# A change to a kernel

A Trainium2 kernel in Tile. Each change is traced through the code before it is run; then its result is given, and at the end why.

## The inputs

From the reference program:

~~~python
D_MODEL = 1024
BATCH = 1
SEQ = 256
DEPTH = 2
GRID_W = 64
CTX_LEN = 256
N_EVEN = (DEPTH + 1) // 2
N_ODD = DEPTH // 2
N_MOD = 6
EPS = 1e-6
NEG_BIG = -1e9
LB_MIN = 1e-30
HG_WIDTH = D_MODEL // 2
HG_HEAD_DIM = 128
HG_HEADS = HG_WIDTH // HG_HEAD_DIM
HG_CHUNK = 64
RG_WIDTH = D_MODEL - HG_WIDTH
RG_BLOCKS = 8
RG_BLOCK = RG_WIDTH // RG_BLOCKS
RG_CONV = 4
RG_C = 8.0
EVEN_SPLITS = (HG_WIDTH, HG_WIDTH, HG_WIDTH, HG_WIDTH, HG_WIDTH, RG_WIDTH, RG_WIDTH)
EVEN_IN = 5 * HG_WIDTH + 2 * RG_WIDTH
NA_HEADS = 16
NA_HEAD_DIM = D_MODEL // NA_HEADS
NA_KR = 8
NA_KC = 16
NA_QB = 16
NA_CB = NA_QB + NA_KC
D_FF = 2816
N_EXPERTS = 8
TOP_K = 2
D_FF_EXPERT = 2816
kernel_name = "hybrid_hgrn2_rglru_natten_moe_dit"
_drawn_inputs = setup_inputs
def setup_inputs(seed: int = 0) -> dict:
    key = jax.random.key(seed)
    keys = iter(jax.random.split(key, 40))
    f32 = jnp.float32
    D = D_MODEL
    def nrm(shape, scale):
        return jax.random.normal(next(keys), shape, f32) * scale
    def gain(shape):
        return 1.0 + nrm(shape, 0.1)
    a0 = jax.random.uniform(next(keys), (N_EVEN, 2, RG_WIDTH), f32, 0.9, 0.999)
    p0 = a0 ** (1.0 / RG_C)
    return {
        "x": nrm((BATCH, SEQ, D), 1.0),
        "c": nrm((BATCH, D), 1.0),
        "ctx": nrm((BATCH, CTX_LEN, D), 1.0),
        "c_ctx": nrm((D,), 1.0),
        "w_mod": nrm((DEPTH, D, N_MOD * D), 0.5 * D ** -0.5),
        "b_mod": nrm((DEPTH, N_MOD * D), 0.05),
        "norm_mix_g": gain((DEPTH, D)),
        "norm_ffn_g": gain((DEPTH, D)),
        "ev_w_in": nrm((N_EVEN, D, EVEN_IN), D ** -0.5),
        "ev_w_out": nrm((N_EVEN, D, D), D ** -0.5),
        "hg_lb_logits": nrm((N_EVEN, 2, HG_WIDTH), 1.0),
        "hg_onorm_g": gain((N_EVEN, HG_WIDTH)),
        "rg_conv_w": nrm((N_EVEN, RG_CONV, RG_WIDTH), RG_CONV ** -0.5),
        "rg_conv_b": nrm((N_EVEN, RG_WIDTH), 0.1),
        "rg_wa": nrm((N_EVEN, 2, RG_BLOCKS, RG_BLOCK, RG_BLOCK), RG_BLOCK ** -0.5),
        "rg_ba": nrm((N_EVEN, 2, RG_WIDTH), 0.1),
        "rg_wx": nrm((N_EVEN, 2, RG_BLOCKS, RG_BLOCK, RG_BLOCK), RG_BLOCK ** -0.5),
        "rg_bx": nrm((N_EVEN, 2, RG_WIDTH), 0.1),
        "rg_lambda": jnp.log(p0) - jnp.log1p(-p0),
        "na_w_qkv": nrm((N_ODD, D, 3 * D), D ** -0.5),
        "na_w_o": nrm((N_ODD, D, D), D ** -0.5),
        "na_q_g": gain((N_ODD, NA_HEAD_DIM)),
        "na_k_g": gain((N_ODD, NA_HEAD_DIM)),
        "na_rpb": nrm((N_ODD, NA_HEADS, 2 * NA_KR - 1, 2 * NA_KC - 1), 0.5),
        "ffn_w1": nrm((N_EVEN, D, D_FF), D ** -0.5),
        "ffn_w3": nrm((N_EVEN, D, D_FF), D ** -0.5),
        "ffn_w2": nrm((N_EVEN, D_FF, D), D_FF ** -0.5),
        "moe_router": nrm((N_ODD, D, N_EXPERTS), D ** -0.5),
        "moe_w1": nrm((N_ODD, N_EXPERTS, D, D_FF_EXPERT), D ** -0.5),
        "moe_w3": nrm((N_ODD, N_EXPERTS, D, D_FF_EXPERT), D ** -0.5),
        "moe_w2": nrm((N_ODD, N_EXPERTS, D_FF_EXPERT, D), D_FF_EXPERT ** -0.5),
    }
def setup_inputs(seed=0):
    import zlib
    import numpy as np
    out = dict(_drawn_inputs(seed))
    spreads = {}
    factors = {'hg_onorm_g': 3.46,
     'rg_ba': 4.349,
     'rg_bx': 3.129,
     'na_q_g': 7.579,
     'na_k_g': 8.0,
     'na_rpb': 4.793}
    for name, (base, spread) in spreads.items():
        noise = np.random.default_rng([zlib.crc32(name.encode()), seed]).standard_normal(out[name].shape)
        drawn = base * np.exp(spread * noise) if base else spread * noise
        out[name] = jnp.asarray(drawn.astype(out[name].dtype))
    for name, factor in factors.items():
        out[name] = (out[name] * factor).astype(out[name].dtype)
    return out
~~~

## The kernel

This version passes the check below. Parts that the changes do not touch are left out, as marked.

~~~python
from collections import deque
from contextlib import ExitStack, contextmanager
import numpy as np
import concourse.bass as bass
import concourse.tile as tile
from concourse import mybir
F32 = mybir.dt.float32
F32R = mybir.dt.float32r
I32 = mybir.dt.int32
U32 = mybir.dt.uint32
U8 = mybir.dt.uint8
AF = mybir.ActivationFunctionType
# ... lines 13 to 15 left out
D = 1024
KT = D // 128
NTOK = 512
NL = 256
# ... lines 20 to 22 left out
NE = 8
CAP = 96
EBLOCKS = [512, 512, 384]
RING = 4
NHI = 6
RING2 = 5
AHEAD = 150
# ... lines 30 to 35 stand in the diff
def _vec_layout():
    off = 0
    for name, n in (("c", 16), ("bm0", 48), ("bm1", 32), ("gm0", 8), ("gf0", 8), ("gm1", 8), ("lbl", 8), ("onorm", 4),
                    ("convw", 16), ("convb", 4), ("ba", 8), ("bx", 8), ("lam", 8), ("qg", 1), ("kg", 1),
                    ("invd", 1), ("invh", 1), ("eps", 1), ("sel", 2)):
# ... lines 41 to 44 left out
def sub(ap, off, dims):
    return bass.AP(tensor=ap.tensor, offset=ap.offset + off, ap=[ap.ap[0]] + [list(d) for d in dims])
def body(tc, A, out):
# ... lines 48 to 50 left out
    def sb(name, side="left"):
        return tc.tile_pool(name=name, bufs=1, side=side, reuse_waits="tile")
    const = ctx.enter_context(sb("const"))
    ring = ctx.enter_context(tc.tile_pool(name="ring", bufs=RING))
    wp = ctx.enter_context(tc.tile_pool(name="wp", bufs=NHI))
    banks = {}
    def psum_phase(**bufs):
        if "x" in banks:
            banks["x"].close()
        banks.clear()
        banks["x"] = x = ExitStack()
        banks["pool"] = x.enter_context(tc.tile_pool(name="ps", bufs=1, space=PSUM, reuse_waits="tile"))
        banks["bufs"] = bufs
    def ps(tag, n=512):
        t = banks["pool"].tile([128, 512], F32, name="ps_" + tag, tag=tag, bufs=banks["bufs"][tag])
        return t[:, :n] if n != 512 else t
    psum_phase(mm=4, hg=2, md=1, x=1)
    vec = const.tile([128, NVEC], F32, name="vec")
    sp.dma_start(vec, A["vec"])
    def V(name, a=0, n=None):
        o, m = _VEC[name]
        return vec[:, o + a:o + a + (m if n is None else n)]
    ident = const.tile([128, 128], F32, name="ident")
    sp.dma_start(ident, A["ident"])
    hT = A["hT"].rearrange("(k p) t -> p k t", p=128)
# ... lines 76 to 82 stand in the diff
    def chunk(src):
        turns.append(turns.pop(0))
        n, c = src.shape[1:]
        if turns[-1] is not wp:
            raw = turns[-1].tile([128, 2048], F32, name="raw", tag="raw")
            v = raw[:, :n * c].rearrange("p (n c) -> p n c", n=n)
# ... lines 89 to 91 left out
        for i, tag in ((0, "whi"), (n // 2, "wlo")):
            raw = wp.tile([128, 1024], F32, name=tag, tag=tag)[:, :n // 2 * c].rearrange("p (n c) -> p n c", c=c)
            sp.dma_start(raw, src[:, i:i + n // 2, :])
            v += [raw[:, k, :] for k in range(n // 2)]
        return v
    def halves(v):
        k, c = v.shape[1:]
        hi = wp.tile([128, 1024], F32R, name="whi", tag="whi")[:, :k * c].rearrange("p (k c) -> p k c", k=k)
        lo = wp.tile([128, 1024], F32R, name="wlo", tag="wlo")[:, :k * c].rearrange("p (k c) -> p k c", k=k)
        with tc.high_priority(offset=AHEAD if len(turns) == 1 else AHEAD2):
            latest[:] = act.copy(hi, v), dve.tensor_tensor(lo, v, hi.bitcast(F32), op=OP.subtract)
        return hi, lo
    latest = []
    @contextmanager
    def behind(*ops):
        with ExitStack() as x:
            for op in ops or latest:
                x.enter_context(tc.issue_after(op.ins))
            yield
    def weights(src, kt, cols, by):
        v = stream(src, kt, cols)
        if by == "k":
            return [halves(v[:, i * kt // 2:(i + 1) * kt // 2, :]) for i in range(2)]
        return [halves(v[:, :, i * cols // 2:(i + 1) * cols // 2]) for i in range(2)]
    def mm3(o, sh, sl, mh, ml, start, stop):
        pe.matmul(o, sh, mh, start=start, stop=False)
        pe.matmul(o, sh, ml, start=False, stop=False)
        pe.matmul(o, sl, mh, start=False, stop=stop)
    def split(hi, lo, src):
        return act.copy(hi, src), dve.tensor_tensor(lo, src, hi.bitcast(F32), op=OP.subtract)
    modp = ctx.enter_context(tc.tile_pool(name="modp", bufs=2))
    cond = const.tile([128, KT, 32], F32, name="cond")
    dve.memset(cond, 0.0)
    csig = cond[:, :, 0:2]
    cv = V("c").rearrange("p (k c) -> p k c", c=2)
# ... lines 127 to 137 stand in the diff
    def mod_finish():
        while pending:
            layer, blk, row = pending.pop()
            if by_feature(layer, blk):
                q = ps("x")
                for i in range(4):
                    pe.transpose(q[:, 128 * i:128 * i + 128], row[:, 128 * i:128 * i + 128], ident)
                m = modc[layer][:, 4 * blk:4 * blk + 4, :]
                dve.tensor_reduce(m, q.rearrange("p (a g b) -> p a b g", a=4, g=4)[:, :, 0:2, :], axis=AX.X, op=OP.add)
                dve.tensor_tensor(m, m, V("bm%d" % layer, 4 * blk, 4)[:, :, None].to_broadcast([128, 4, 2]), op=OP.add)
            else:
                p = ps("x")
                pe.matmul(p, selr, row[0], start=True, stop=False)
                pe.matmul(p, selr, row[1], start=False, stop=True)
                r = {2: gt1r, 4: GF, 5: gt2r}[blk // 2][:, 512 * (blk % 2):512 * (blk % 2) + 512]
# ... lines 153 to 171 stand in the diff
        if background and next(background[0], background) is background:
            background.pop(0)
    def finish():
        while background:
            step()
    def gain_cols(name, layer, which, gname):
        g = const.tile([128, KT, 2], F32, name=name)
        dve.scalar_tensor_tensor(g, modc[layer][:, 8 * which:8 * which + 8, :], 1.0,
                                 V(gname)[:, :, None].to_broadcast([128, KT, 2]), op0=OP.add, op1=OP.mult)
        return g
    def rstd_rows(acc, inv_n, n=4):
        cp = ps("hg", n)
        for j in range(n):
            pe.matmul(cp[:, j:j + 1], acc[:, 128 * j:128 * j + 128], inv_n, start=True, stop=True)
        r = rsqrt(cp, n, 1.0, modp)
        bp = ps("hg", 128 * n)
        for j in range(n):
            pe.matmul(bp[:, 128 * j:128 * j + 128], r[:, j:j + 1].to_broadcast([128, 128]), ident,
                      start=True, stop=True)
        return bp
    def rsqrt(x, n, scale, tp):
        v, y, b = (tp.tile([128, n], F32, name=f"rsq{i}", tag=f"rsq{i}_{n}", bufs=2) for i in range(3))
        dve.tensor_scalar(v, x, scale, EPS, op0=OP.mult, op1=OP.add)
        dve.tensor_scalar(y.bitcast(I32), v.bitcast(I32), -0.5, 1597463007.0, op0=OP.mult, op1=OP.add)
        for _ in range(3):
            dve.tensor_tensor(b, y, y, op=OP.mult)
            dve.scalar_tensor_tensor(b, b, -0.5, v, op0=OP.mult, op1=OP.mult)
# ... lines 199 to 207 stand in the diff
            else:
# ... lines 209 to 214 stand in the diff
        for k in ks:
            u = tp.tile([128, NL], F32, name="u", tag="u", bufs=4)
            shift = modc[layer][:, 8 * which_shift + k, 1 - s:2 - s]
            dve.scalar_tensor_tensor(u, h[:, k, c], G[:, k, 1 - s:2 - s], rstd, op0=OP.mult, op1=OP.mult)
            act.activation(uhi[:, k, c], u, AF.Identity, bias=shift)
            dve.scalar_tensor_tensor(ulo[:, k, c], u, shift, uhi[:, k, c].bitcast(F32), op0=OP.add, op1=OP.subtract)
    def norm_T(tp, *a):
        with tc.high_priority():
            for s in range(2):
                modulate(tp, a[0], stream_rstd(tp, a[0], s), s, range(KT), *a[1:])
    upx = ExitStack()
    up = upx.enter_context(sb("up"))
    Uhi = up.tile([128, KT, NTOK], F32R, name="Uhi", tag="Uhi")
    Ulo = up.tile([128, KT, NTOK], F32R, name="Ulo", tag="Ulo")
    w_in = A["w_in"]
    with sb("n0") as tp:
# ... lines 231 to 242 stand in the diff
            for k in range(4 * kk, 4 * kk + 4):
# ... lines 244 to 250 stand in the diff
            pp = [ps("mm"), ps("mm")]
            for n, s in ((NL, 0), (NL, 1)) if m == streams else ((NTOK, 0),):
                t = slice(n * s, n * s + n)
                for i, (hi, lo) in enumerate(w2):
                    for n_, k in enumerate(order):
                        mm3(pp[i][:, t], hi[:, k, :], lo[:, k, :], Uhi[:, k, t], Ulo[:, k, t], n_ == 0, n_ == KT - 1)
                    use(m + i, pp[i], t)
            step()
    def proj_N(w, col, tiles, use, n=2):
        for half in range(n):
            w2 = weights(w[:, col + 256 * half:col + 256 * half + 256], KT, 256, "k")
            for t in tiles:
                p = ps("mm", 256)
                tt = slice(128 * t, 128 * t + 128)
                for k in range(KT):
                    hi, lo = (x[:, k % 4, :] for x in w2[k // 4])
                    pe.matmul(p, Uhi[:, k, tt], hi, start=k == 0, stop=False)
                    pe.matmul(p, Uhi[:, k, tt], lo, start=False, stop=False)
                    pe.matmul(p, Ulo[:, k, tt], hi, start=False, stop=k == KT - 1)
                use(t, half, p)
# ... lines 271 to 277 left out
    with sb("mk", "right") as kp:
        xor = kp.tile([128, 128], F32, name="xor")
        ge = kp.tile([128, 8, 128], U8, name="ge")
        sp.dma_start(xor, A["xor"])
# ... lines 282 to 288 left out
    lam = V("lam")
# ... lines 290 to 307 left out
    RA = []
    def rglru(i, p):
        j = i % 2
        if j == 0:
            RA.append(rgp.tile([128, 2, 2, NTOK], F32, name="ra", tag="ra"))
        ra = RA[-1]
        bd = rgp.tile([128, 2, 2, 128], F32, name="bd", tag="bd")
        sp.dma_start(bd, A["rg_bd"][i])
        xp = rgp.tile([128, 2, 259], F32, name="xp", tag="xp")
        pool.memset(xp[:, :, 0:2], 0.0)
        pool.memset(xp[:, :, 258:259], 0.0)
        act.copy(xp[:, :, 2:258], p.rearrange("p (s t) -> p s t", s=2))
        xf = rgp.tile([128, NTOK], F32, name="xc", tag="xc", bufs=2)
        xc = xf.rearrange("p (s t) -> p s t", s=2)
        act.activation(xc, xp[:, :, 0:256], AF.Identity, bias=V("convb", i, 1), scale=V("convw", 4 * i, 1))
        for t in range(1, 4):
            dve.scalar_tensor_tensor(xc, xp[:, :, t:t + 256], V("convw", 4 * i + t, 1), xc, op0=OP.mult, op1=OP.add)
        for d in range(2):
            for g, (dst, bias) in enumerate(((ra, "ba"), (RI, "bx"))):
                q = ps("md")
                pe.matmul(q, bd[:, g, d, :], xf, start=True, stop=True)
                act.activation(dst[:, j, d, :], q, AF.Sigmoid, bias=V(bias, 4 * d + i, 1))
            dve.tensor_scalar(ra[:, j, d, :], ra[:, j, d, :], lsp[:, 4 * d + i:4 * d + i + 1], None, op0=OP.mult)
        dve.tensor_tensor(RI[:, j], RI[:, j], xf[:, None, :].to_broadcast([128, 2, NTOK]), op=OP.mult)
        if j == 0:
            return
        act.activation(RT, ra, AF.Tanh, scale=-1.0)
        act.activation(ra, ra, AF.Exp)
        dve.tensor_scalar(RT, RT, 0.0, None, op0=OP.max)
        for j in range(2):
            a2 = rgp.tile([128, 2, NTOK], F32, name="a2", tag="a2")
            act.activation(a2, ra[:, j], AF.Square)
            dve.scalar_tensor_tensor(RT[:, j], a2, 1.0, RT[:, j], op0=OP.add, op1=OP.mult)
        act.activation(RT, RT, AF.Sqrt)
        for j in range(2):
            r, gx, o = ra[:, j], RI[:, j], RG[:, i - 1 + j, :]
            dve.tensor_tensor(gx, gx, RT[:, j], op=OP.mult)
            dve.tensor_tensor_scan(o, r[:, 0, :], gx[:, 0, :], 0.0, op0=OP.mult, op1=OP.add)
            hb = rgp.tile([128, 2, NTOK], F32, name="a2", tag="a2")[:, 0, :]
            for s in range(2):
                e = [(-1, 256)]
                m = 256 * s + 255
# ... lines 350 to 362 stand in the diff
    SO = sop.tile([128, 4, NTOK], F32, name="SO")
    lbt = [const.tile([128, 8], F32, name=f"lbt{i}") for i in range(2)]
    dve.tensor_tensor(lbt[0], V("lbl"), V("lbl"), op=OP.subtract)
    act.activation(lbt[0], lbt[0], AF.Exp)
# ... lines 367 to 390 left out
    def take_v(t, half, p):
        act.copy(Vn[:, t, 256 * half:256 * half + 256], p)
    def hgrn(m):
        with tc.high_priority(offset=HG):
            hgrn_(m)
    def hgrn_(m):
# ... lines 397 to 407 left out
        act.copy(diag, p.rearrange("p (i t) -> p i t", i=4))
        T, n, l = F, NTOK, 1
        q0, k0 = Q[:, 0, :], K[:, 0, :]
        while l < 256:
            nb = NTOK // (2 * l)
            if l < 128:
                Km = hgp.tile([128, NTOK], F32, name="Km", tag="Km", bufs=2)
                act.copy(Km.rearrange("p (a b c) -> p a b c", b=2, c=l), sub(k0, 0, [(2 * l, nb), (NTOK + l, 2), (1, l)]))
# ... lines 416 to 484 left out
    acc = sop.tile([128, NTOK], F32, name="sqacc")
    with tc.high_priority():
# ... lines 487 to 493 left out
        rstd = rstd_rows(acc, V("invh"))
# ... lines 495 to 526 left out
    Uhi, Ulo = Mhi, Mlo
# ... lines 528 to 543 left out
    Uhi = up.tile([128, KT, NTOK], F32R, name="Uhi", tag="Uhi")
    Ulo = up.tile([128, KT, NTOK], F32R, name="Ulo", tag="Ulo")
# ... lines 546 to 548 left out
    held = []
    for f0, fn in FBLOCKS:
# ... lines 551 to 570 left out
        for c0 in range(0, D, D if last else 512):
            parts = []
            for nf, hh, hl, f0 in held:
                nc_ = 2048 // nf
# ... lines 575 to 581 left out
                    p = ps("mm")
# ... lines 583 to 591 left out
        held = []
# ... lines 593 to 596 left out
    Uhi = up.tile([128, KT, NTOK], F32R, name="Uhi", tag="Uhi")
    Ulo = up.tile([128, KT, NTOK], F32R, name="Ulo", tag="Ulo")
    norm_T(nrm, H, G3, 1, 0, Uhi, Ulo)
    background.append(mod((1, 8), (1, 9), (1, 10), (1, 11)))
    for _ in range(2):
        step()
    for t in range(2):
        for g in range(2):
            p = ps("md")
            for i in range(4):
                pe.transpose(p[:, 128 * i:128 * i + 128], H[:, 4 * g + i, 256 + 128 * t:384 + 128 * t], ident)
            act.copy(HN[:, t, 512 * g:512 * g + 512], p)
# ... lines 609 to 612 left out
    QT = atp.tile([128, KT, NL], F32, name="QT")
    qkx = ExitStack()
    qp = qkx.enter_context(sb("qkp"))
    def qk_part(col, tiles, done):
        nt, t0 = len(tiles), tiles[0]
        for c in range(0, D, 256):
            raw = qp.tile([128, nt, 256], F32, name="raw", tag="raw", bufs=3)
            ssq = qp.tile([128, nt, 4], F32, name="ssq", tag="ssq", bufs=2)
            def use(t, half, p):
                act.copy(raw[:, t - t0, :], p)
                sq = qp.tile([128, 256], F32, name="sqh", tag="sqh", bufs=2)
                act.activation(sq, p, AF.Square)
                dve.tensor_reduce(ssq[:, t - t0, :], sq.rearrange("p (h d) -> p h d", h=4), axis=AX.X, op=OP.add)
            proj_N(A["w_qkv"], col + c, tiles, use, 1)
            r = rsqrt(ssq.rearrange("p t h -> p (t h)"), 4 * nt, 1.0 / 64, qp)
            x = raw.rearrange("p t (h d) -> p (t h) d", h=4)
# ... lines 629 to 631 left out
            later.append((raw, nt, c // 128, done))
# ... lines 633 to 635 left out
    def turn_qk():
        raw, nt, k, done = later.pop(0)
        for t in range(0, nt, 2):
            p = ps("hg")
            for i in range(4):
                pe.transpose(p[:, 128 * i:128 * i + 128], raw[:, t + i % 2, 128 * (i // 2):128 * (i // 2) + 128], ident)
            done(t, k, p.rearrange("p (k t) -> p k t", k=2))
    def put_k(t, k, p):
        act.activation(kT[:, k:k + 2, 128 * t:128 * t + 256], p, AF.Copy, scale=V("kg"))
# ... lines 645 to 647 left out
    dve.tensor_scalar(qgs, V("qg"), 64 ** -0.5, None, op0=OP.mult)
    VN = atp.tile([128, 4, D], F32, name="VN")
    qk_part(D, range(4), put_k)
    qk_part(0, (2, 3), put_q)
    def put_v(t, half, p, c4):
        act.copy(VN[:, t, 512 * c4 + 256 * half:512 * c4 + 256 * half + 256], p)
    def v_part(c4):
        proj_N(A["w_qkv"], 2 * D + 512 * c4, range(4), lambda t, half, p: put_v(t, half, p, c4))
    v_part(0)
    turn_qk()
    qkx.close()
# ... lines 659 to 665 stand in the diff
        sp.dma_start(bias, A["bias"][2 * k:2 * k + 2, :, t].rearrange("h p c -> p h c"))
        S = [ps(tag), ps(tag)]
        for b, s in enumerate(S):
            r = slice(64 * b, 64 * b + 64)
            pe.matmul(s, QT[r, k, 128 * t:128 * t + 128], kT[r, k, :], start=True, stop=True)
        for b, s in enumerate(S):
            dve.tensor_tensor(s[:, 256:512], s[:, 256:512], bias[:, b], op=OP.add)
            st = smp.tile([128, 3], F32, name="st", tag="st", bufs=6)
            dve.tensor_reduce(st[:, 0:1], s, axis=AX.X, op=OP.max, negate=True)
            E[2 * k + b, t] = e = smp.tile([128, NTOK], F32, name="e", tag="e", bufs=EB)
# ... lines 676 to 678 left out
    finish()
    for g in range(2):
        c = slice(512 * g, 512 * g + 512)
        t = modp.tile([128, 512], F32, name="grow", tag="modrow")
        sp.dma_start(t, A["gf1"][:, c].to_broadcast([128, 512]))
# ... lines 684 to 688 left out
    wr = rowa.tile([128, KT, NE], F32, name="wr")
    sp.dma_start(wr, A["router"].rearrange("(k p) e -> p k e", p=128))
    X0 = mo.tile([128, KT, CAP], F32, name="X0")
# ... lines 692 to 698 left out
    dve.memset(ones, 1.0)
    ptx = ExitStack()
    ptp = ptx.enter_context(sb("ptp", "right"))
    aox = ExitStack()
    aop = aox.enter_context(sb("aop"))
# ... lines 704 to 733 stand in the diff
    dve.tensor_reduce(shs, shw.rearrange("p k e -> p e k"), axis=AX.X, op=OP.add)
    shl = const.tile([128, NE], F32, name="shl")
    p = ps("x", NE)
    pe.matmul(p, ones, shs, start=True, stop=True)
    dve.tensor_copy(shl, p)
# ... lines 739 to 745 stand in the diff
    UN = rt.tile([128, 2, D], F32, name="UN")
    sel = const.tile([128, 2, NE], F32, name="selr")
    mx = const.tile([128, 2, 8], F32, name="mx")
    oh = const.tile([128, 2, 2, NE], F32, name="oh")
    lg = rt.tile([128, 2, NE], F32, name="lg")
    prod = [ps("py", NE) for _ in range(2)]
    def logits(t, g):
# ... lines 753 to 756 left out
        act.copy(UT, p)
# ... lines 758 to 760 left out
    units = [(e, j) for e in range(NE) for j in range(len(EBLOCKS))]
    c0s = [0, 4, 8]
    def chunks():
        def up(e, j):
            for k in range(KT):
                yield A["moe_u%d" % j][e, k]
        yield from up(*units[0])
        for n, (e, j) in enumerate(units):
            if n + 1 < len(units):
                yield from up(*units[n + 1])
            for c in range(c0s[j], c0s[j] + EBLOCKS[j] // 128):
                yield A["moe_d"][e, c]
    coming, split_ahead, chores = chunks(), deque(), deque()
    def prefetch(n):
        while len(split_ahead) < n:
            c = next(coming, None)
            if c is None:
                break
            split_ahead.append(chunk(c))
    for g in range(2):
        wo = sum((weights(A["w_o"][512 * kk:512 * kk + 512, 512 * g:512 * g + 512], 4, 512, "k") for kk in range(2)), [])
        if g:
            prefetch(2)
        for t in range(2):
            p = ps("mm")
            tt = slice(128 * t, 128 * t + 128)
            for k in range(KT):
                hi, lo = (x[:, k % 2, :] for x in wo[k // 2])
                pe.matmul(p, Ahi[:, k, tt], hi, start=k == 0, stop=False)
                pe.matmul(p, Ahi[:, k, tt], lo, start=False, stop=False)
                pe.matmul(p, Alo[:, k, tt], hi, start=False, stop=k == KT - 1)
            c = slice(512 * g, 512 * g + 512)
            with tc.high_priority():
                tmp = modp.tile([128, 512], F32, name="tmp", tag="modrow")
# ... lines 795 to 801 left out
    UNh = mo2.tile([128, 2, D], F32R, name="UNh")
    UNl = mo2.tile([128, 2, D], F32R, name="UNl")
    DO = {}
    gate = mo2.tile([128, 2, NE], F32, name="gate")
    pos = mo2.tile([128, 2, NE], F32, name="pos")
# ... lines 807 to 813 stand in the diff
        dve.tensor_tensor(DO[e2][:, t], iot[:, None, :CAP].to_broadcast([128, 2, CAP]),
                          pos[:, t, e2:e2 + 2, None].to_broadcast([128, 2, CAP]), op=OP.is_equal)
    def route(t):
        s = rt.tile([128, 1], F32, name="s1", tag="s1", bufs=2)
# ... lines 818 to 821 left out
        mf = rt.tile([128, 2], F32, name="mf", tag="mf", bufs=2)
        dve.max(mx[:, t, :], lg[:, t, :])
        dve.max_index(mi, mx[:, t, :], lg[:, t, :])
        dve.tensor_scalar(mf, mi[:, 0:2], 1.0, None, op0=OP.add)
# ... lines 826 to 832 stand in the diff
        dve.tensor_tensor(pos[:, t, :], p, sel[:, t, :], op=OP.mult)
        place(t, 0)
        return r
    placed = []
# ... lines 837 to 840 left out
    prefetch(LOOK)
# ... lines 842 to 845 left out
    X = {0: X0}
    def fill(e, k, v):
        placed[:] = [act.activation(X[e][:, k, :], v, AF.Identity, bias=shc[:, k:k + 1])]
    with tc.high_priority():
        first = [ps("py") for _ in range(2)]
        for t in range(2):
            for k in range(KT):
                pe.matmul(first[k // 4][:, CAP * (k % 4):CAP * (k % 4) + CAP], UN[:, t, 128 * k:128 * k + 128],
                          DO[0][:, t, 0, :].bitcast(F32), start=t == 0 and k % 4 == 0, stop=t == 1 and k % 4 == 3)
        for k in range(KT):
            fill(0, k, first[k // 4][:, CAP * (k % 4):CAP * (k % 4) + CAP])
    with behind(*placed):
        for t in range(2):
            split(UNh[:, t], UNl[:, t], UN[:, t])
    def gates():
# ... lines 861 to 869 left out
        p = ps("x", NE)
        for t in range(2):
            pe.matmul(p, ones, sel[:, t, :], start=t == 0, stop=t == 1)
        dve.tensor_copy(cnt[:, 0:NE], p)
        dve.tensor_reduce(cnt[:, NE:NE + 1], p, axis=AX.X, op=OP.max)
# ... lines 875 to 877 left out
    ex = ctx.enter_context(tc.tile_pool(name="ex", bufs=2, side="right", reuse_waits="tile"))
    HT, HIDDEN, PY = {}, {}, {}
    gt2x = ex.tile([128, 512], F32, name="gt2x", bufs=1)
    for b in range(2):
        r = slice(64 * b, 64 * b + 64)
        act.copy(gt2x[r, :], gt2r[r, 512 * b:512 * b + 512])
    def gather(e2):
        both = (e2, e2 + 1) if e2 else (1,)
        if e2:
            for t in range(2):
                place(t, e2)
                yield
        for e in both:
            X[e] = ex.tile([128, KT, CAP], F32, name="X", tag="X") if e % 3 else mo.tile([128, KT, CAP], F32, name="X0")
        for g in range(0, KT, 2):
            p = ps("x", 4 * CAP)
            for k in range(g, g + 2):
                v = p[:, 2 * CAP * (k - g):2 * CAP * (k - g) + 2 * CAP]
                for t in range(2):
                    for n, u in enumerate((UNh, UNl)):
                        pe.matmul(v, u[:, t, 128 * k:128 * k + 128], DO[e2][:, t].rearrange("p e c -> p (e c)"),
                                  start=k == g and t + n == 0, stop=k > g and t + n == 2)
            yield
            for k in range(g, g + 2):
                for e in both:
                    at = 2 * CAP * (k - g) + CAP * (e % 2)
                    fill(e, k, p[:, at:at + CAP])
            yield
    def chore():
        while chores:
# ... lines 908 to 930 stand in the diff
        act.activation(s[1][64:128, :fn], p[2][0:64, :], AF.Silu)
        dve.tensor_tensor(h[0][:, :fn], s[0][:, :fn], p[1], op=OP.mult)
        dve.tensor_tensor(h[1][0:64, :fn], s[1][64:128, :fn], p[2][64:128, :], op=OP.mult)
        HIDDEN[e, j] = h
    def turn(e, j):
        nc_ = EBLOCKS[j] // 128
        h = HIDDEN.pop((e, j))
# ... lines 938 to 944 stand in the diff
                pe.transpose(sub(p, at, [(CAP, 2), (1, 64)]), h[0][:, f], ident)
                pe.transpose(sub(p, at + 64, [(CAP, 2), (1, 32)]), h[1][0:64, f], ident[0:64, 0:64])
            (act.copy if c0 else dve.tensor_copy)(hT_[:, c0:c0 + n, :].rearrange("p c t -> p (c t)"), p)
        HT[e, j] = hT_
# ... lines 949 to 954 stand in the diff
            w = next_weights()
# ... lines 956 to 966 stand in the diff
            p = ps("x", NL)
            for t in range(2):
                n = 64 // (1 + i)
                o = DO[e - e % 2][:, t, e % 2, 64 * i:64 * i + n].bitcast(F32)
                for r in range(0, 128, n):
                    pe.matmul(p[r:r + n, 128 * t:128 * t + 128], o, ident, start=t == 0, stop=t == 1, tile_position=(0, r))
            act.copy(d, p)
            yield
        Y = []
        for b in range(3):
            y = modp.tile([128, 512], F32, name="y", tag="modrow")
            dve.tensor_tensor(y, PY[e][b], gt2r[:, 512 * b:512 * b + 512] if b < 2 else gt2x, op=OP.mult)
            Y.append([ex.tile([128, 512], F32R, name=n, tag=n, bufs=3) for n in ("Yh", "Yl")])
            split(*Y[b], y)
            yield
        for g in range(2):
            c = slice(512 * g, 512 * g + 512)
            r = slice(64 * g, 64 * g + 64)
            for t in range(2):
# ... lines 986 to 992 left out
                if e == NE - 1:
                    sp.dma_start(out[128 * t:128 * t + 128, c], HN[:, t, c])
                yield
    w13(0, 0)
    for n, (e, j) in enumerate(units):
        if j == 0 and (e == 0 or e % 2 and e + 1 < NE):
            chores.append(gather(e + e % 2))
# ... lines 1000 to 1002 left out
        if j == len(EBLOCKS) - 1:
            chores.append(scatter(e))
    for _ in chores.popleft():
        pass
    def overflow(e, at):
# ... lines 1008 to 1014 stand in the diff
        act.copy(T2, p)
        for k in range(KT):
            p = ps("x", 128)
            for i, u in enumerate((UNh, UNl)):
# ... lines 1019 to 1022 left out
        py = [ps("py"), ps("py")]
        for j, fn in enumerate(EBLOCKS):
            for a in range(2):
                pp = [ps("mm", fn) for _ in range(2)]
                for k in range(KT):
                    w = chunk(A["moe_u%d" % j][e, k])
                    for i in range(2):
                        pe.matmul(pp[i], X2[:, k, :], w[2 * i + a], start=k == 0, stop=k == KT - 1)
# ... lines 1031 to 1037 stand in the diff
                act.copy(hT2[:, :fn], p)
                for c in range(fn // 128):
                    w = chunk(A["moe_d"][e, c0s[j] + c])
                    for g in range(2):
                        pe.matmul(py[g], hT2[:, 128 * c:128 * c + 128], w[a][:, 512 * g:512 * g + 512],
                                  start=j + a + c == 0, stop=j == 2 and a == 1 and c == fn // 128 - 1)
        Y = [ex.tile([128, 512], F32, name="Y", tag="hN0", bufs=2) for _ in range(2)]
        for g in range(2):
            act.copy(Y[g], py[g])
        for t in range(2):
            for g in range(2):
# ... lines 1049 to 1051 left out
                tmp = modp.tile([128, 512], F32, name="tmp2", tag="modrow")
                dve.scalar_tensor_tensor(tmp, p, gate[:, t, e:e + 1], gt2r[:, c], op0=OP.mult, op1=OP.mult)
                dve.tensor_tensor(HN[:, t, c], HN[:, t, c], tmp, op=OP.add)
    most = nc.values_load(cnt[0:1, NE:NE + 1], min_val=0, max_val=NL)
    with tc.If(most > CAP):
        for e in range(NE):
            n = nc.values_load(cnt[0:1, e:e + 1], min_val=0, max_val=NL)
            for at in range(CAP, NL, 128):
                with tc.If(n > at):
# ... lines 1061 to 1065 left out
def bias_table(rpb):
    q, k = np.arange(NL)[:, None], np.arange(NL)[None, :]
# ... lines 1068 to 1070 left out
    return np.where(inside, t, np.float32(-1e9)).reshape(NA_HEADS, 2, 128, NL).transpose(0, 2, 1, 3)
def layout(I):
# ... lines 1073 to 1078 left out
    per = {
# ... lines 1080 to 1091 left out
        "invd": np.full((128, 1), 1.0 / D, f), "invh": np.full((128, 1), 1.0 / 512, f),
# ... lines 1093 to 1115 left out
    for j, fn in enumerate(EBLOCKS):
# ... lines 1117 to 1120 left out
def kernel(**inputs):
# ... lines 1122 to 1124 left out
    arrays, A = {}, {}
    for name, a in layout({k: np.asarray(v) for k, v in inputs.items()}).items():
        arrays[f"in_{name}"] = a
        A[name] = nc.dram_tensor(f"in_{name}", a.shape, mybir.dt.from_np(a.dtype), kind="ExternalInput").ap()
# ... lines 1129 to 1133 left out
~~~

## The check

Each version is built for the chip and then run in the instruction-level simulator with its race detector on. The run must end, and the outputs must be finite and agree with the reference within bounds. A version can fail by a data race, a semaphore race, a deadlock, NaN or inf, wrong values, a read of memory that it has not written, or a refusal by the build. The simulator fills memory that was never written with NaN and refuses most reads of bytes that still belong to an earlier tile. Tile gives a tile its slot at its first write; tiles of one tag take their slots in the order in which the code first writes them, while other ready work may be reordered; a deadlock over slots is found when the kernel is built. The race detector takes semaphore waits and drains, with what follows from them, as order. Queue order serves between TensorE's matmuls and transposes, except in the row-tile case below; on another engine it does not order a compute instruction's write after an earlier compute instruction's read, whatever the distance. It also counts as data races, when nothing orders them, two engines on one PSUM bank and 32-partition quadrant, reads included; two matmuls from different row tiles of one tiling mode into one bank and quadrant; and two Pool instructions in which different Q7 cores both read or both write the same 16 partitions, the cores being counted from each operand's start partition. A wait on an engine's compute instruction covers its earlier compute instructions. Most reads of SBUF or PSUM bytes last written under another tensor's name are refused, padding included.

## Change 1, to the kernel above

~~~diff
--- before.py
+++ after.py
@@ -30,6 +30,7 @@
 AHEAD2 = 50
 HG = 300
 LOOK = 12
+SLOTS = RING + RING2 + NHI - 1
 EPS = 1e-6
 FBLOCKS = [(0, 512), (512, 512), (1024, 512), (1536, 512), (2048, 512), (2560, 256)]
 _VEC = {}
@@ -76,7 +77,7 @@
     turns = [ring]
     def stream(src, kt, cols):
         turns.append(turns.pop(0))
-        raw = turns[-1].tile([128, 2048], F32, name="raw", tag="raw")
+        raw = turns[-1].tile([128, 2048], F32, name="raw", tag="raw", bufs=RING if len(turns) == 2 else None)
         v = raw[:, :kt * cols].rearrange("p (k c) -> p k c", k=kt)
         sp.dma_start(v, src.rearrange("(k p) c -> p k c", p=128))
         return v
@@ -127,11 +128,14 @@
     act.activation(csig, cv, AF.Sigmoid)
     dve.tensor_tensor(csig, csig, cv, op=OP.mult)
     modc = [const.tile([128, 48, 2], F32, name=f"modc{i}") for i in range(2)]
-    def mod_half(p, layer, blk, half):
-        w = stream(A["w_mod"][layer, 512 * half:512 * half + 512, 512 * blk:512 * blk + 512], 4, 512)
-        for j in range(4):
-            pe.matmul(p[32 * j:32 * j + 32, :], cond[:, 4 * half + j, :], w[:, j, :],
-                      start=half == 0, stop=half == 1, tile_position=(0, 32 * j))
+    def mod_load(layer, blk):
+        return [stream(A["w_mod"][layer, 512 * half:512 * half + 512, 512 * blk:512 * blk + 512], 4, 512)
+                for half in range(2)]
+    def mod_products(p, ww):
+        for half, w in enumerate(ww):
+            for j in range(4):
+                pe.matmul(p[32 * j:32 * j + 32, :], cond[:, 4 * half + j, :], w[:, j, :],
+                          start=half == 0, stop=half == 1, tile_position=(0, 32 * j))
     pending = []
     def by_feature(layer, blk):
         return layer == 0 or blk < 4 or blk in (6, 7)
@@ -153,19 +157,19 @@
                 dve.tensor_tensor(r, r, p, op=OP.add)
     def mod(*blks):
         for layer, blk in blks:
+            ww = mod_load(layer, blk)
+            yield
             p = ps("md" if "md" in banks["bufs"] else "mm")
-            for half in range(2):
-                mod_half(p, layer, blk, half)
-                if half:
-                    mod_finish()
-                    if by_feature(layer, blk):
-                        row = modp.tile([128, 512], F32, name="modrow", tag="modrow")
-                        act.copy(row, p)
-                    else:
-                        row = [modp.tile([128, 512], F32R, name="modrow", tag="modrow") for _ in range(2)]
-                        split(*row, p)
-                    pending.append((layer, blk, row))
-                yield
+            mod_products(p, ww)
+            mod_finish()
+            if by_feature(layer, blk):
+                row = modp.tile([128, 512], F32, name="modrow", tag="modrow")
+                act.copy(row, p)
+            else:
+                row = [modp.tile([128, 512], F32R, name="modrow", tag="modrow") for _ in range(2)]
+                split(*row, p)
+            pending.append((layer, blk, row))
+            yield
         mod_finish()
     background = []
     def step():
@@ -199,9 +203,8 @@
             latest_y[:] = [dve.scalar_tensor_tensor(y, b, 1.5, y, op0=OP.add, op1=OP.mult)]
         return y
     latest_y = []
-    def stream_rstd(tp, h, s):
+    def squares(tp, h, s, acc):
         c = slice(256 * s, 256 * s + 256)
-        acc = tp.tile([128, NL], F32, name="sqacc", tag="sqacc", bufs=2)
         for k in range(KT):
             if k == 0:
                 act.activation(acc, h[:, k, c], AF.Square)
@@ -209,6 +212,9 @@
                 sq = tp.tile([128, NL], F32, name="sq", tag="sq", bufs=2)
                 act.activation(sq, h[:, k, c], AF.Square)
                 dve.tensor_tensor(acc, acc, sq, op=OP.add)
+    def stream_rstd(tp, h, s):
+        acc = tp.tile([128, NL], F32, name="sqacc", tag="sqacc", bufs=2)
+        squares(tp, h, s, acc)
         return rstd_rows(acc, V("invd"), 2)
     def modulate(tp, h, rstd, s, ks, G, layer, which_shift, uhi, ulo):
         c = slice(256 * s, 256 * s + 256)
@@ -231,12 +237,28 @@
         H0 = tp.tile([128, KT, NTOK], F32, name="H0")
         for s in range(2):
             sp.dma_start(H0[:, :, NL * s:NL * s + NL], hT[:, :, NL * s:NL * s + NL])
-        rstd = [stream_rstd(tp, H0, s) for s in range(2)]
+        turns.append(tp)
+        early = {blk: mod_load(0, blk) for blk in (2, 0)}
+        acc = tp.tile([128, NTOK], F32, name="sqacc")
+        for s in range(2):
+            squares(tp, H0, s, acc[:, 256 * s:256 * s + 256])
         G = const.tile([128, KT, 2], F32, name="G0")
         first = []
+        def early_products(blk):
+            p = ps("md")
+            mod_products(p, early[blk])
+            mod_finish()
+            row = modp.tile([128, 512], F32, name="modrow", tag="modrow")
+            act.copy(row, p)
+            pending.append((0, blk, row))
         for kk in range(2):
-            background.append(mod((0, 2 + kk), (0, kk)))
-            finish()
+            early_products(2 + kk)
+            if kk == 0:
+                bp = rstd_rows(acc, V("invd"))
+                rstd = [bp[:, 256 * s:256 * s + 256] for s in range(2)]
+                wfirst = [stream(w_in[:, 2560 + 256 * m:2816 + 256 * m], KT, 256) for m in range(2)]
+            early_products(kk)
+            mod_finish()
             g = slice(4 * kk, 4 * kk + 4)
             dve.scalar_tensor_tensor(G[:, g], modc[0][:, 8 + 4 * kk:12 + 4 * kk, :], 1.0,
                                      V("gm0")[:, g, None].to_broadcast([128, 4, 2]), op0=OP.add, op1=OP.mult)
@@ -244,7 +266,13 @@
                 for s in range(2):
                     modulate(tp, H0, rstd[s], s, [k], G, 0, 0, Uhi, Ulo)
             if kk == 0:
-                first = sum((weights(w_in[:, 2560 + 256 * m:2816 + 256 * m], KT, 256, "c") for m in range(2)), [])
+                early.update((blk, mod_load(0, blk)) for blk in (3, 1))
+                first = [halves(v[:, :, 128 * i:128 * i + 128]) for v in wfirst for i in range(2)]
+                first = [(ps("mm"), hi, lo) for hi, lo in first]
+            for p, hi, lo in first if kk == 0 else ():
+                for k in range(4):
+                    mm3(p, hi[:, k, :], lo[:, k, :], Uhi[:, k, :], Ulo[:, k, :], k == 0, False)
+        turns[:] = [ring]
     def proj_T(w, col, ntile, use, order=range(KT), streams=None):
         for m in range(0, ntile, 2):
             w2 = weights(w[:, col + 128 * m:col + 128 * m + 256], KT, 256, "c")
@@ -350,13 +378,10 @@
                 dve.tensor_tensor_scan(sub(hb, m, e), sub(r[:, 1, :], m, e), sub(gx[:, 1, :], m, e),
                                        hb[:, 0:1] if s else 0.0, op0=OP.mult, op1=OP.add)
             dve.tensor_tensor(o, o, hb, op=OP.add)
-    pp = [ps("mm") for _ in range(4)]
-    for kk in range(2):
-        for i, (hi, lo) in enumerate(first):
-            for k in range(4 * kk, 4 * kk + 4):
-                mm3(pp[i], hi[:, k, :], lo[:, k, :], Uhi[:, k, :], Ulo[:, k, :], k == 0, k == KT - 1)
-            if kk:
-                rglru(i, pp[i])
+    for i, (p, hi, lo) in enumerate(first):
+        for k in range(4, KT):
+            mm3(p, hi[:, k, :], lo[:, k, :], Uhi[:, k, :], Ulo[:, k, :], False, k == KT - 1)
+        rglru(i, p)
     rgx.close()
     sox = ExitStack()
     sop = sox.enter_context(sb("sop", "right"))
@@ -659,7 +684,7 @@
     smx = ExitStack()
     smp = smx.enter_context(sb("smp", "right"))
     E, PT, O = {}, {}, {}
-    EB = 8
+    EB = 7
     def scores(n, tag="mm"):
         k, t = divmod(n, 2)
         bias = smp.tile([128, 2, NL], F32, name="bias", tag="bias", bufs=3)
@@ -704,30 +729,29 @@
     Ahi = aop.tile([128, KT, NL], F32R, name="Ahi")
     Alo = aop.tile([128, KT, NL], F32R, name="Alo")
     def transposes(h):
-        PT[h] = ptp.tile([128, 4, NL], F32, name="PT", tag="PT", bufs=2)
+        PT[h] = ptp.tile([128, 4, NL], F32, name="PT", tag="PT", bufs=3)
         for t in range(2):
             e = E.pop((h, t))
             p = ps("hg")
             for i in range(4):
                 pe.transpose(p[:, 128 * i:128 * i + 128], e[:, 128 * i:128 * i + 128], ident)
             act.copy(PT[h][:, :, 128 * t:128 * t + 128], p.rearrange("p (k t) -> p k t", k=4))
-    def values(h):
-        k, b = divmod(h, 2)
-        if b == 0:
-            O[k] = ps("md", NL)
-        pt = PT.pop(h)
+    def values(k):
+        o = ps("md", NL)
+        pt = [PT.pop(2 * k + b) for b in range(2)]
         for i in range(4):
-            pe.matmul(O[k][64 * b:64 * b + 64, :], VN[:, i, 64 * h:64 * h + 64], pt[:, i, :],
-                      start=i == 0, stop=i == 3, tile_position=(0, 64 * b))
-        if b == 1:
-            split(Ahi[:, k, :], Alo[:, k, :], O.pop(k))
+            for b in range(2):
+                h = 2 * k + b
+                pe.matmul(o[64 * b:64 * b + 64, :], VN[:, i, 64 * h:64 * h + 64], pt[b][:, i, :],
+                          start=i == 0, stop=i == 3, tile_position=(0, 64 * b))
+        split(Ahi[:, k, :], Alo[:, k, :], o)
     for h in range(NA_HEADS + 3):
         if 0 < h < NA_HEADS:
             scores(h)
         if 2 <= h <= NA_HEADS + 1:
             transposes(h - 2)
-        if h >= 3:
-            values(h - 3)
+        if h >= 4 and h % 2 == 0:
+            values(h // 2 - 2)
     shw = ptp.tile([128, KT, NE], F32, name="shw")
     dve.tensor_tensor(shw, wr, shc[:, :, None].to_broadcast([128, KT, NE]), op=OP.mult)
     shs = ptp.tile([128, NE], F32, name="shs")
@@ -739,7 +763,7 @@
     ptx.close()
     smx.close()
     atx.close()
-    psum_phase(mm=3, tr=1, py=3, x=1)
+    psum_phase(mm=3, py=3, x=2)
     rtx = ExitStack()
     rt = rtx.enter_context(sb("rt", "right"))
     hs = rt.tile([128, 2, 2], F32, name="hs")
@@ -807,7 +831,7 @@
     cnt = mo2.tile([128, NE + 1], I32, name="cnt")
     dop = ctx.enter_context(tc.tile_pool(name="dop", bufs=2, reuse_waits="tile"))
     ring2 = ctx.enter_context(tc.tile_pool(name="ring2", bufs=RING2, reuse_waits="tile"))
-    turns += [ring] * (RING - 1) + [ring2] * RING2 + [wp] * NHI
+    turns[:] = [ring] * (RING - 2) + [ring2] * RING2 + [wp] * NHI + [ring] * 2
     def place(t, e2):
         if t == 0:
             DO[e2] = dop.tile([128, 2, 2, CAP], F32R, name="DO", tag="DO")
@@ -826,7 +850,7 @@
         dve.tensor_tensor(oh[:, t], iot[:, None, 0:NE].to_broadcast([128, 2, NE]),
                           mf[:, :, None].to_broadcast([128, 2, NE]), op=OP.is_equal)
         dve.tensor_tensor(sel[:, t, :], oh[:, t, 0, :], oh[:, t, 1, :], op=OP.add)
-        p = ps("tr", NE)
+        p = ps("x", NE)
         if t:
             pe.matmul(p, ones, sel[:, 0, :], start=True, stop=False)
         pe.matmul(p, tri, sel[:, t, :], start=t == 0, stop=True)
@@ -908,23 +932,40 @@
             if next(chores[0], chores) is not chores:
                 return
             chores.popleft()
+    held = []
     def next_weights():
-        prefetch(LOOK + 1)
+        prefetch(SLOTS - len(held))
         chore()
-        return split_ahead.popleft()
+        held.append(split_ahead.popleft())
+        return held[-1]
+    counts = {}
+    @contextmanager
+    def third_group(e):
+        if e not in counts:
+            counts[e] = pe.value_load(cnt[0:1, e:e + 1], min_val=0, max_val=NL)
+        with tc.tile_critical(sync_engine=mybir.EngineType.PE, no_gpsimd_drain=True):
+            with pe.If(counts[e] > 64):
+                yield
+        held.clear()
     def w13(e, j, at_half=None):
         fn = EBLOCKS[j]
         p = [ps("mm", fn) for _ in range(3)]
         for k in range(KT):
             w = next_weights()
-            for b in range(3):
+            for b in range(2):
                 for q in range(4):
-                    a, n = (q // 2, q % 2) if b < 2 else (q % 2, q // 2)
-                    g, which = (n, b) if b < 2 else (2, n)
-                    pe.matmul(p[b][32 * q:32 * q + 32, :], X[e][:, k, 32 * g:32 * g + 32], w[2 * which + a],
+                    a, g = q // 2, q % 2
+                    pe.matmul(p[b][32 * q:32 * q + 32, :], X[e][:, k, 32 * g:32 * g + 32], w[2 * b + a],
                               start=k == 0, stop=k == KT - 1, tile_position=(0, 32 * q))
             if k == KT // 2 - 1 and at_half:
                 at_half()
+        dve.memset(p[2], 0.0)
+        ww = list(held)
+        with third_group(e):
+            for k in range(KT):
+                for q in range(4):
+                    pe.matmul(p[2][32 * q:32 * q + 32, :], X[e][:, k, 64:96], ww[k][q],
+                              start=k == 0, stop=k == KT - 1, tile_position=(0, 32 * q))
         s = [ex.tile([128, 512], F32, name="hs", tag="hs", bufs=2) for _ in range(2)]
         h = [ex.tile([128, 512], F32, name="hN%d" % i, tag="hN%d" % i, bufs=2) for i in range(2)]
         act.activation(s[0][:, :fn], p[0], AF.Silu)
@@ -938,7 +979,7 @@
         hT_ = ex.tile([128, 4, 2 * CAP], F32, name="hT", tag="hT", bufs=2)
         for c0 in range(0, nc_, 2):
             n = min(2, nc_ - c0)
-            p = ps("tr", 2 * CAP * n)
+            p = ps("x", 2 * CAP * n)
             for c in range(n):
                 f = slice(128 * (c0 + c), 128 * (c0 + c) + 128)
                 at = 2 * CAP * c
@@ -949,6 +990,7 @@
     def down(e, j):
         if j == 0:
             PY[e] = [ps("py") for _ in range(3)]
+            dve.memset(PY[e][2], 0.0)
         hT_ = HT.pop((e, j))
         nc_ = EBLOCKS[j] // 128
         for c in range(nc_):
@@ -956,11 +998,20 @@
             if (e, j) == units[-2] and c == 1:
                 turn(*units[-1])
             z, y = j == 0 and c == 0, j == len(EBLOCKS) - 1 and c == nc_ - 1
-            for b in range(3):
+            for b in range(2):
                 for q in range(4):
-                    a, g, col = (q // 2, q % 2, b) if b < 2 else (q % 2, 2, q // 2)
+                    a, g = q // 2, q % 2
                     pe.matmul(PY[e][b][32 * q:32 * q + 32, :], hT_[:, c, CAP * a + 32 * g:CAP * a + 32 * g + 32],
-                              w[a][:, 512 * col:512 * col + 512], start=z, stop=y, tile_position=(0, 32 * q))
+                              w[a][:, 512 * b:512 * b + 512], start=z, stop=y, tile_position=(0, 32 * q))
+        ww = list(held)
+        with third_group(e):
+            for c in range(nc_):
+                z, y = j == 0 and c == 0, j == len(EBLOCKS) - 1 and c == nc_ - 1
+                for q in range(4):
+                    a, col = q % 2, q // 2
+                    pe.matmul(PY[e][2][32 * q:32 * q + 32, :], hT_[:, c, CAP * a + 64:CAP * a + 96],
+                              ww[c][a][:, 512 * col:512 * col + 512], start=z, stop=y, tile_position=(0, 32 * q),
+                              skip_group_check=True)
     def scatter(e):
         DT = [ex.tile([128, NL], F32R, name="DT%d" % i, tag="DT%d" % i, bufs=1) for i in range(2)]
         for i, d in enumerate(DT):
@@ -1008,7 +1059,7 @@
         D2 = modp.tile([128, 2, 128], F32, name="D2", tag="modrow")
         T2 = ex.tile([128, NL], F32, name="T2", tag="DT0", bufs=1)
         X2 = ex.tile([128, KT, 128], F32, name="X2", tag="X")
-        p = ps("tr", NL)
+        p = ps("x", NL)
         for t in range(2):
             dve.tensor_scalar(D2[:, t, :], iot, float(at), pos[:, t, e:e + 1], op0=OP.add, op1=OP.is_equal)
             pe.transpose(p[:, 128 * t:128 * t + 128], D2[:, t, :], ident)
@@ -1031,7 +1082,7 @@
                 hN = modp.tile([128, 512], F32, name="hN", tag="modrow")
                 act.activation(hN[:, :fn], pp[0], AF.Silu)
                 dve.tensor_tensor(hN[:, :fn], hN[:, :fn], pp[1], op=OP.mult)
-                p = ps("tr", fn)
+                p = ps("x", fn)
                 for i in range(fn // 128):
                     pe.transpose(p[:, 128 * i:128 * i + 128], hN[:, 128 * i:128 * i + 128], ident)
                 hT2 = ex.tile([128, 512], F32, name="hT2", tag="hs", bufs=2)
~~~

### Trace

1. The diff, hunk by hunk.
   - `SLOTS = 4 + 5 + 6 - 1 = 14`.
   - `stream` passes `bufs=RING` while `turns` has two entries.
   - `mod_half` becomes `mod_load` plus `mod_products`; `mod` still yields twice per block.
   - `squares` is split from `stream_rstd`.
   - `n0` adds a `raw` tag in `tp`, a 512-wide `sqacc`, early block loads, and four `mm` banks held early. The later product loop keeps k 4..7.
   - Attention: `EB` 8 to 7, `PT` bufs 2 to 3, `values` per head pair.
   - PSUM phase: `tr` goes, `x` becomes 2.
   - `turns[:]` is a new list of 15.
   - Every shown `ps("tr")` becomes `ps("x")`.
   - `next_weights` records `held`. Group 2 of `w13` and `down` moves into `third_group`, a critical section with `pe.If`, after a DVE memset of its bank.

2. `n0` loads. With `turns = [ring, tp]` the picks alternate ring, tp. Blocks 2 and 0 give four streams, `wfirst` two, blocks 3 and 1 four: five per pool, four slots each. The fifth in ring is block 1, half 0, and needs one free slot. Block 2's products come earlier, in `early_products(2)`, so a slot is free. Every `tp` raw tile is read before the `with` closes, and `turns[:] = [ring]` follows.

3. `n0` dataflow.
   - kk=0: `early_products(2)` queues block 2, `early_products(0)` finishes it, and `mod_finish()` finishes 0. `G[:, 0:4]` reads modc 8..11 (block 2) and the shift reads 0..3 (block 0), both written.
   - kk=1: blocks 3 and 1 give 12..15 and 4..7.
   - `modrow` has two slots with at most one row pending when another is written.
   - `rstd_rows(acc, V("invd"))` with n=4 writes `cp` and `bp`, two `hg` banks. `bp` is read in both trips, and no other `hg` tile is written there.
   - `modulate` takes `h` from SBUF and `rstd` from PSUM, so VectorE gets one PSUM tensor. That is inside the Trainium skill's PSUM rule.

4. Split accumulation. `first` holds four `mm` tiles. Trip kk=0 runs k 0..3 with `start` at k=0 and `stop=False`; the later loop runs 4..7 with `start=False`. Does another group clear the written bits? kk=1 uses `md` and `x`, and all four `mm` banks belong to `first`. By the skill's zero-region rule, in this kernel, which has no transposes of 1- or 2-byte elements, only a `first_mm` matmul in the same bank clears them. `halves` uses four of six `whi`/`wlo` slots, so no slot is starved.

5. SBUF of `n0`: new are raw 4 × 8 KiB and a 2 KiB `sqacc`. The named parts are H0 16, raw 32, sqacc 2, sq 2, u 4, U 32, ring 32 and wp 48, or 168 KiB. Constants are partly left out, so no total can be formed, but about 40 KiB remain of roughly 208.

6. `mod` now holds two ring tiles from one step to the next. Could four be held? Each background step loads one block or consumes it, and only `background[0]` runs. Other streams are consumed by their own `halves`. Two of four slots stay in circulation. `finish()` precedes the MoE chunks. The step count per block stays 2, so modc is complete at the same steps as before.

7. Attention slots.
   - At trip h, scores 0..h have made 2(h+1) `e` tiles, and transposes through h-3 have freed 2(h-2). Six are live, under 7.
   - PT at h=4: heads 0, 1, 2, three live, then `values(0)` frees 0 and 1. h=5 adds 3; h=6 adds 4, again three. At h=18 `values(7)` reads 14 and 15, written at h=16 and 17.
   - The two column tiles write partitions 0..63 and 64..127 of one bank, different quadrants with the same rows. Interleaved `start` flags clear only their own quadrants.
   - Space changes by +4 KiB for PT and -2 KiB for `e`; the total cannot be formed.

8. PSUM phase: 3 + 3 + 2 = 8 banks. The printed `tr` users (`route`, `turn`, both in `overflow`) are all renamed. Whether an omitted line such as 753 names `tr` cannot be seen. `gather` holds one `x` over a yield while `turn` may need another; two exist, and the `fill` releases it at the next yield.

9. Chunk rotation. `prefetch(2)` used two ring slots. The list then gives ring 2, ring2 5, wp 6, ring 2, so chunk 15 returns to ring as chunk 0's slot. Period 15 matches 4+5+6 slots. In `w13`, k=0 has 14 ahead and 0 held; k=7 ends with 8 held and 6 ahead. Nothing is fetched while `held` grows, as the target is 14 - held. After `held.clear()` eight chunks are fetched, into slots whose last readers are already in the code. No slot cycle appears.

10. Is `ww` right? `w13` takes 8 chunks. `at_half` sits in omitted lines; the chunk order (all of the next up, then down) leaves it no `next_weights` call, so `ww` is exactly k=0..7. In `down`, `ww` has nc_ = 4, 4, 3 entries, each taken in the c loop. The old group 2 had a = q%2, which = q//2, so `w[2*which + a]` is `w[q]`, as in `ww[k][q]`. Down uses `a, col = q % 2, q // 2`, as before.

11. Skipped branch. `iot` is one-based (`mf` is index + 1 and compared with it) and `pos` is an inclusive count times `sel`. Column 64 therefore means pos 65, used exactly when count > 64. Skipped, `p[2]` is zero by memset, SiLU of 0 times 0 is 0, and `PY[e][2]` stays zero with all-zero scatter columns. Nothing unwritten is read.

12. Taken branch. `w13` starts at k=0, which overwrites the zeros. `down` starts at j=0, c=0, and j=1, 2 accumulate with bits set by j=0. The same count decides all three. Other banks' starts cannot clear these bits. DVE writes leave the bits alone, as the PSUM skill page says, which is harmless here.

13. Is the memset early enough? `memset(PY[e][2])` now comes before the first write of PY[e][0]. It needs a bank of expert e-1. `scatter(e-1)` is queued after `down(e-1,2)`. The eight chores in `w13(e,1)` reach its three PY reads by the fifth. A gather ahead of it (10 steps, queued at j=0) is long done. These reads precede `down(e,0)`, so no cycle.

14. Ordering at the section. The matmuls inside read `ww`, X, `hT_` and write a bank that DVE just memset; ACT and DVE read it after. Everything inside is on PE, the named sync engine, and Tile orders a critical section as one unit on its tiles' dependencies. `value_load` reads `cnt`, written by two DVE ops before `w13(0, 0)` in the code, so the read has a producer. Whether the section's end signals matmul completion rests on the builder; no printed line contradicts it.

15. Name clashes: `held` is rebound after the FFN loop finished with it, and `first` is rebound long after `rglru`. `in first if kk == 0 else ()` parses as one conditional iterable.

16. Weighing: no certain fault was found. The riskiest new access is the ACT and DVE read of `p[2]` after conditional matmuls, closed by `dve.memset(p[2], 0.0)` and the PE-synced section. Remaining doubts are the SBUF totals, register or critical-section rules, and an unseen `tr`. The forecast is a pass.

Verdict before the run: it passes the check (chance of passing: 68 in 100).

### Result

The version passed the check. It also gave the right result on a Trainium2 chip.

## Why change 1 passed

A near version deadlocked:

~~~text
DeadlockException: Deadlock detected!
Tile raw_8031 (needed by I-8032, InstDMACopy from kernel.py::90) is waiting for a slot of tag 'raw' (without tag= or offset=, a tile's tag is its name) of pool 'ring' (bufs=4); all of that tag's slots are held by raw_7926, raw_7928, raw_8027, raw_8029.
Tile DO_10682 (needed by I-10683, InstTensorTensor from kernel.py::838) is waiting for a slot of tag 'DO' (without tag= or offset=, a tile's tag is its name) of pool 'dop' (bufs=2); all of that tag's slots are held by DO_8076, DO_9225.
[cut]
~~~

From that version to this one:

~~~diff
--- before.py
+++ after.py
@@ -832,5 +832,5 @@
     dop = ctx.enter_context(tc.tile_pool(name="dop", bufs=2, reuse_waits="tile"))
     ring2 = ctx.enter_context(tc.tile_pool(name="ring2", bufs=RING2, reuse_waits="tile"))
-    turns += [ring] * (RING - 1) + [ring2] * RING2 + [wp] * NHI
+    turns[:] = [ring] * (RING - 2) + [ring2] * RING2 + [wp] * NHI + [ring] * 2
     def place(t, e2):
         if t == 0:
~~~

The easiest place to break is the slot rotation. `third_group` sits after the loop and reads `ww[k][q]` for all eight chunks. No chunk of a `w13` can therefore give up its slot until all eight are loaded. The two `prefetch(2)` chunks have already taken two of the ring's four slots before `turns` is rebuilt.

`turns[:] = [ring] * (RING - 2) + [ring2] * RING2 + [wp] * NHI + [ring] * 2` sends chunks 2 and 3 to ring, 4 to 8 to ring2, 9 to 14 to wp and 15 to 18 to ring. Chunk 15 is the first to reuse a slot, that of chunk 0. `prefetch(SLOTS - len(held))` keeps held plus fetched chunks at 14, within 15 slots.

The near version's `turns +=` starts from `[ring]`, so chunks 2 to 5 all go to ring. Chunk 4 needs chunk 0's slot, chunk 0 waits for the first conditional section, and that section reads chunk 4. The message fits: four `raw` tiles fill `ring` and raw_8031, likely chunk 4, waits. The `DO` wait is likely a consequence. The slot rule comes from the message and the stated rules; the cycle comes from the code.

The trace in hindsight. The forecast was right. Step 9 decided it: two ring slots spent, then "ring 2, ring2 5, wp 6, ring 2", so chunk 15 meets chunk 0's slot. Its counts hold: 14 ahead before the first pop, 8 held and 6 ahead after k=7. Its remark on period 15 would not separate the near version, whose list also has 15 entries; the start of the list does.

Step 5 is false where it counts "a 2 KiB `sqacc`" as new: two 1 KiB buffers stood there before, so growth is 0.

Step 16 ranked the `p[2]` access as riskiest, while the near run shows the rotation was. Steps 8, 13 and 14 leaned on left-out lines or builder behaviour. The pass settles the SBUF totals, an unseen `tr` and, for these inputs, the ordering after the section.

To carry over. When a late conditional section makes a group of streamed tiles live together, list which pool each tile takes, counting those fetched before the rotation is set, and check that no pool reuses a slot within the group.
